# A change to a kernel

A Trainium2 kernel in Tile. Each change is traced through the code before it is run; then its result is given, and at the end why.

## The inputs

From the reference program:

~~~python
D_MODEL = 1024
BATCH = 1
SEQ = 512
DEPTH = 2
CHUNK = 64
EPS = 1e-6
CONV_W = 4
N_BRANCH = 4
BR_WIDTH = D_MODEL // 2
RG_BLOCKS = 8
RG_BLOCK = BR_WIDTH // RG_BLOCKS
RG_C = 8.0
SSD_HEAD_DIM = 64
SSD_HEADS = BR_WIDTH // SSD_HEAD_DIM
SSD_GROUPS = 2
SSD_HPG = SSD_HEADS // SSD_GROUPS
SSD_STATE = 128
SSD_XBC = BR_WIDTH + 2 * SSD_GROUPS * SSD_STATE
ML_HEADS = 4
ML_HEAD_DIM = BR_WIDTH // ML_HEADS
RET_HEADS = 4
RET_QK_DIM = 64
RET_V_DIM = BR_WIDTH // RET_HEADS
ROPE_BASE = 10000.0
IN_WIDTHS = (
    BR_WIDTH, BR_WIDTH,
    SSD_XBC, BR_WIDTH, SSD_HEADS,
    BR_WIDTH, BR_WIDTH, BR_WIDTH, BR_WIDTH, BR_WIDTH,
    ML_HEADS, ML_HEADS,
    RET_HEADS * RET_QK_DIM, RET_HEADS * RET_QK_DIM,
    BR_WIDTH, BR_WIDTH,
    N_BRANCH * D_MODEL,
)
W_IN = sum(IN_WIDTHS)
SPLIT_POINTS = tuple(int(v) for v in np.cumsum(IN_WIDTHS)[:-1])
kernel_name = 'hybrid_rglru_ssd_mlstm_retention_encoder'
_first_inputs = setup_inputs
_narrow_inputs = setup_inputs
~~~

The reference program's inputs, by name, type and shape:

~~~text
x: float32 [1, 512, 1024]
norm_g: float32 [2, 1024]
w_in: float32 [2, 1024, 10768]
a_conv_w: float32 [2, 4, 512]
a_conv_b: float32 [2, 512]
a_gate_a_w: float32 [2, 8, 64, 64]
a_gate_a_b: float32 [2, 512]
a_gate_x_w: float32 [2, 8, 64, 64]
a_gate_x_b: float32 [2, 512]
a_lambda: float32 [2, 512]
b_conv_w: float32 [2, 4, 1024]
b_conv_b: float32 [2, 1024]
b_dt_bias: float32 [2, 8]
b_a_log: float32 [2, 8]
b_d_skip: float32 [2, 8]
b_norm_g: float32 [2, 512]
c_i_bias: float32 [2, 4]
c_f_bias: float32 [2, 4]
c_norm_g: float32 [2, 512]
d_norm_g: float32 [2, 512]
w_branch: float32 [2, 4, 512, 1024]
w_out: float32 [2, 1024, 1024]
final_norm_g: float32 [1024]
~~~

## The kernel

This version passes the check below. Parts that the changes do not touch are left out, as marked.

~~~python
import math
from contextlib import ExitStack
import concourse.bass as bass
import concourse.tile as tile
from concourse import mybir
from concourse._compat import with_exitstack
F32 = mybir.dt.float32
F32R = mybir.dt.float32r
AF = mybir.ActivationFunctionType
ALU = mybir.AluOpType
AX = mybir.AxisListType
L = 2
S = 512
D = 1024
P = 128
NT = S // P
W = 512
EPS = 1e-6
KT = D // P
OFF = {}
_o = 0
for _n, _w in (("ax", 512), ("az", 512), ("xbc", 1024), ("bz", 512), ("dt", 8),
               ("cq", 512), ("ck", 512), ("cv", 512), ("co", 512), ("cz", 512),
               ("ci", 4), ("cf", 4), ("dq", 256), ("dk", 256), ("dv", 512),
               ("dz", 512), ("g", 4096)):
    OFF[_n] = _o
    _o += _w
BLOCKS = (
    [("cv", 1)]
    + [("ax", b) for b in range(2)]
    + [("xbc", b) for b in range(4)]
    + [("bz", None)]
    + [("cq", b) for b in range(2)]
    + [("ck", b) for b in range(2)]
    + [("az", b) for b in range(2)]
)
def plan():
    u = []
    def proj(name, b, w=256):
        for h in range(2):
            u.append(("in", OFF[name] + 256 * b, h))
    def merge(n):
        for b in range(4):
            proj("g", 4 * n + b)
            u.append(("br", n, 256 * b))
    def wide(*names):
        for name in names:
            for q in range(4):
                u.append(("in4", OFF[name], q))
    for name, b in BLOCKS:
        if b is None:
            wide(name)
        else:
            proj(name, b)
    merge(0)
    merge(1)
    wide("dq", "dv", "co", "cz", "dz")
    merge(2)
    merge(3)
    for q in range(4):
        u.append(("out4", 0, q))
    for b in range(2, 4):
        for h in range(2):
            u.append(("out", 256 * b, h))
    return u
PLAN = plan()
NU = len(PLAN)
WARM = 14
C_ID, C_TRI, C_MID, C_NEG, C_DE, C_CD, C_KD, C_N = (
    0, 128, 256, 384, 512, 516, 518, 522)
D_DM, D_DS, D_COS, D_SIN, D_N = 0, 512, 768, 1024, 1280
# ... lines 72 to 74 left out
def body(ctx, tc, x_in, wu, wz, ag, pp, br, fg, cst, cstd, out, xs, rows):
    nc = tc.nc
    mm, V, A, G = nc.tensor.matmul, nc.vector, nc.scalar, nc.gpsimd
    cp = ctx.enter_context(tc.tile_pool(name="cp", bufs=1))
    lp = ctx.enter_context(tc.tile_pool(name="lp", bufs=1))
    wp = ctx.enter_context(tc.tile_pool(name="wp", bufs=1))
    hp = ctx.enter_context(tc.tile_pool(name="hp", bufs=1))
    sp = ctx.enter_context(tc.tile_pool(name="sp", bufs=1))
    pm = ctx.enter_context(tc.tile_pool(name="pm", bufs=4, space=bass.MemoryType.PSUM))
    px = ctx.enter_context(tc.tile_pool(name="px", bufs=8 - 4, space=bass.MemoryType.PSUM))
    NH = 36
    NTR = 10
    NTM = 5
    uid = [0]
    def nm(s):
        uid[0] += 1
        return f"{s}_{uid[0]}"
    def heap(name, shape=(P, 512), dt=F32):
        return hp.tile(list(shape), dt, name=nm(name), tag="h", bufs=NH)
    def tran(name, shape=(P, 512), dt=F32):
        return hp.tile(list(shape), dt, name=nm(name), tag="t", bufs=NTR)
    def tmain(name, shape=(P, 512), dt=F32):
        return hp.tile(list(shape), dt, name=nm(name), tag="tm", bufs=NTM)
    def small(name, shape, bufs=2):
        return sp.tile(list(shape), F32, name=nm(name), tag=name, bufs=bufs)
    def psm(shape=(P, 512)):
        return pm.tile(list(shape), F32, name=nm("pm"), tag="pm")
    def psx(shape=(P, 512)):
        return px.tile(list(shape), F32, name=nm("px"), tag="px")
    def bc(ap, n):
        return ap.unsqueeze(len(ap.shape)).to_broadcast(list(ap.shape) + [n])
    def bc1(ap, n):
        sh = list(ap.shape)
        return ap.unsqueeze(1).to_broadcast([sh[0], n] + sh[1:])
    c = cp.tile([P, C_N], F32, name="cst_sb")
# ... lines 110 to 113 left out
    prm = [cp.tile([P, G_N], F32, name=f"pp{l}") for l in range(L)]
    brd = [cp.tile([P, 32], F32, name=f"br{l}") for l in range(L)]
    xt = {}
    def load(dst, src):
        tc.keep_in_program_order(nc.sync.dma_start(dst, src))
    def load_x(src, t, h, q=None):
        xt[t, h] = heap("x")
        tc.keep_in_program_order((q or nc.sync).dma_start(
            xt[t, h], src[t * P:(t + 1) * P, h * 512:(h + 1) * 512]))
    ones = cp.tile([P, P], F32, name="ones")
    mhalf = cp.tile([P, 4], F32, name="mhalf")
    phalf = cp.tile([P, 1], F32, name="phalf")
    ptiny = cp.tile([P, 1], F32, name="ptiny")
    pscale = cp.tile([P, 1], F32, name="pscale")
    cd = cp.tile([P, D_N], F32, name="cstd_sb")
    sD = cp.tile([P, 2, 2, P], F32, name="sD")
    ng0 = cp.tile([P, KT], F32, name="ng0")
    junk1 = cp.tile([P, 1], F32, name="junk1")
    with tc.high_priority():
        load_x(x_in, 0, 0)
        load_x(x_in, 0, 1, nc.scalar)
# ... lines 135 to 138 left out
        G.memset(mhalf, -0.5)
        warm = psx([P, P])
        for _ in range(WARM):
            mm(warm, ones, ones, start=True, stop=True)
    agw0 = heap("agw")
    def late_loads():
        load(prm[0], pp[0])
        load(c[:, P:], cst[:, P:])
        load(agw0, ag[0])
        load(cd, cstd)
        for l in range(1, L):
            load(prm[l], pp[l])
            load(brd[l], br[l:l + 1, :].to_broadcast([P, 32]))
        G.memset(sD, 0.0)
        G.memset(phalf, 0.5)
        G.memset(ptiny, 1e-17)
        G.memset(pscale, 20.0 * math.log(2.0))
    class Stream:
        def __init__(self):
            self.nxt = 0
            self.ready = {}
            self.raw = []
        def load(self):
            i = self.nxt
            self.nxt += 1
            l, r = divmod(i, NU + 2)
            with tc.high_priority():
                if r < 2:
                    n = 4 * 272
                    src = wz[l, r]
                else:
                    n = 1024
                    src = wu[l * NU + r - 2]
                if i < 2:
                    raw = wp.tile([P, n], F32, name=nm("wr"), tag=("wh", "wl")[i], bufs=4)
                else:
                    raw = wp.tile([P, n], F32, name=nm("wr"), tag="wr", bufs=3)
                load(raw, src)
                if i < 5:
                    self.raw.append(raw)
                    return
                self.split(i, raw)
        def split(self, i, raw):
            with tc.high_priority():
                n = raw.shape[1]
                hi = wp.tile([P, n], F32R, name=nm("wh"), tag="wh", bufs=4)
                lo = wp.tile([P, n], F32R, name=nm("wl"), tag="wl", bufs=4)
                h = A.copy(hi, raw)
                if i < 4:
                    fence["A"] = tc.keep_in_program_order(h)
            self.ready[i] = (hi, lo)
            if i >= 5:
                self.low(i, raw)
        def low(self, i, raw):
            with tc.high_priority():
                hi, lo = self.ready[i]
                d = V.tensor_tensor(lo, raw, hi.bitcast(F32), ALU.subtract)
                if i < 4:
                    fence["V"] = tc.keep_in_program_order(d)
        def get(self, i):
            while self.nxt < min(i + 5, L * (NU + 2)):
                self.load()
            return self.ready.pop(i)
    ws = Stream()
    upos = [0]
    def take(n):
        r = [ws.get(upos[0] + j) for j in range(n)]
        upos[0] += n
        return r
    jobs = []
    credit = [0.0]
    def pump(us):
        credit[0] = min(credit[0] + us, 6.0)
        with tc.issue_after(lastpm[0].ins):
            while jobs and credit[0] > 0:
                try:
                    credit[0] -= next(jobs[0][0]) / jobs[0][1]
                except StopIteration:
                    jobs.pop(0)
    lastpm = [None]
    def drain(job):
        while any(j[0] is job for j in jobs):
            for _ in jobs[0][0]:
                pass
            jobs.pop(0)
    def start(job, rate):
        jobs.append((job, rate))
        return job
    def mm3(ps, lh, ll, rh, rl, first, last):
        mm(ps, lh, rh, start=first, stop=False)
        mm(ps, lh, rl, start=False, stop=False)
        lastpm[0] = mm(ps, ll, rh, start=False, stop=last)
        return lastpm[0]
    def proj_T(acts, consume, nu=2):
        us = take(nu)
        for ct in range(2):
            ps = psm()
            n = 4 * nu
            for j in range(n):
                hi, lo = us[j // 4]
                o = (j % 4) * 256 + ct * P
                last = mm3(ps, hi[:, o:o + P], lo[:, o:o + P], acts[j][0], acts[j][1],
                           j == 0, j == n - 1)
            with tc.high_priority():
                consume(ct, ps)
            pump(0.65 * n)
        return last
    def proj_N(acts, consume, w=256, order=range(NT)):
        us = take(2)
        for t in order:
            ps = psm()
            for j in range(8):
                hi, lo = us[j // 4]
                o = (j % 4) * w
                s = slice(t * P, (t + 1) * P)
                mm3(ps[:, :w], acts[j][0][:, s], acts[j][1][:, s],
                    hi[:, o:o + w], lo[:, o:o + w], j == 0, j == 7)
            with tc.high_priority():
                consume(t, ps)
            pump(2.6)
    def proj_W(acts, consume):
        ps = [psm() for _ in range(NT)]
        for q in range(4):
            hi, lo = take(1)[0]
            for t in range(NT):
                s = slice(t * P, (t + 1) * P)
                for i in range(2):
                    j = 2 * q + i
                    o = slice(512 * i, 512 * i + 512)
                    mm3(ps[t], acts[j][0][:, s], acts[j][1][:, s], hi[:, o], lo[:, o], j == 0, j == 7)
                if q == 3:
                    with tc.high_priority():
                        consume(t, ps[t])
                if t % 2:
                    pump(2.6)
    def split(hi, lo, src, scale):
        A.activation(hi, src, AF.Copy, scale=scale)
        V.scalar_tensor_tensor(lo, src, scale, hi.bitcast(F32), ALU.mult, ALU.subtract)
    def pair(name):
        return heap(name + "h", dt=F32R), heap(name + "l", dt=F32R)
    def rsqrt(dst, src, mul, n):
        V.tensor_scalar(dst, src, mul, EPS, ALU.mult, ALU.add)
        G.tensor_tensor(dst, dst, mhalf[:, :n], ALU.pow)
    def transpose4(src, w=P):
        ps = psx()
        for j in range(4):
            nc.tensor.transpose(ps[:, j * P:(j + 1) * P], src[:, j * P:(j + 1) * P], ident)
        return ps
    def softplus(dst, v, shape):
# ... lines 288 to 290 left out
        V.scalar_tensor_tensor(m, v, -1.0, v, ALU.mult, ALU.max)
        A.activation(e, m, AF.Exp, scale=-1.0)
        V.tensor_scalar(m, e, 2.0, None, ALU.add)
        V.reciprocal(m, m)
# ... lines 295 to 302 left out
    def gate2(dst, z):
        A.activation(dst, z, AF.Tanh, scale=0.5)
        V.scalar_tensor_tensor(dst, dst, 1.0, z, ALU.add, ALU.mult)
    ssq = {}
    def square_sum(l, t, col, ap):
        junk = tran("sq")
        A.activation(junk[:, :ap.shape[1]], ap, AF.Square, accum_out=ssq[l][:, t, col:col + 1])
    def partial_sum(l, t):
        v = small("xp", [P, 1], 4)
        V.tensor_reduce(v, ssq[l][:, t, 0:2], AX.X, ALU.add)
        V.tensor_scalar(v, v, 1.0 / D, EPS, ALU.mult, ALU.add)
        return v
    def rstd_of(l, t, part):
        r = small("xr", [P, 1], 4)
        V.tensor_scalar(r, ssq[l][:, t, 2:3], 1.0 / D, part, ALU.mult, ALU.add)
        G.tensor_tensor(r, r, mhalf[:, :1], ALU.pow)
        return r
    def norm_scale(l, t, part):
        r = rstd_of(l, t, part)
        xn = [tmain("xn") for _ in range(2)]
        V.tensor_scalar(xn[0], xt[t, 0], r, None, ALU.mult)
        A.activation(xn[1], xt[t, 1], AF.Copy, scale=r)
        return xn
    def k4(ap):
        return ap.rearrange("p (k s) -> p k s", k=4)
    def norm_turn(l, t, xn, hn):
        for h in range(2):
            ps = transpose4(xn[h])
            o = (slice(None), slice(4 * h, 4 * h + 4), slice(t * P, (t + 1) * P))
            g = prm[l][:, G_NORM + 4 * h:G_NORM + 4 * h + 4]
            V.tensor_tensor(k4(xn[h]), k4(ps), bc(g, P), ALU.mult)
            A.copy(hn[0][o], k4(xn[h]))
            V.tensor_tensor(hn[1][o], k4(xn[h]), hn[0].bitcast(F32)[o], ALU.subtract)
    def head(hn):
        sq_ = ssq[0]
        r = {}
        xn = {}
        def squares(t):
            for h in range(2):
                junk = tran("sq")
                pin(A.activation(junk, xt[t, h], AF.Square, accum_out=sq_[:, t, 2 * h:2 * h + 1]))
        def factor(t):
            v = small("xp", [P, 1], 4)
            pin(V.tensor_scalar(v, sq_[:, t, 0:1], 1.0 / D, EPS, ALU.mult, ALU.add))
            r[t] = small("xr", [P, 1], 4)
            pin(V.tensor_scalar(r[t], sq_[:, t, 2:3], 1.0 / D, v, ALU.mult, ALU.add))
            pin(G.tensor_tensor(r[t], r[t], mhalf[:, :1], ALU.pow))
        def gains(t, h, ps):
            xn[t, h] = heap("xn") if t < 2 else tmain("xn")
            pin(V.tensor_tensor(k4(xn[t, h]), k4(ps), bc(ng0[:, 4 * h:4 * h + 4], P), ALU.mult))
        def turn0():
            dg = small("dg", [P, P], 1)
            pin(V.tensor_scalar(dg, ident, r[0], None, ALU.mult))
            pss = []
            for h in range(2):
                pss.append(psx())
                for j in range(4):
                    s = slice(j * P, (j + 1) * P)
                    pin(mm(pss[h][:, s], xt[0, h][:, s], dg, start=True, stop=True))
            return pss
        def scaled(t):
            xs_ = []
            for h in range(2):
                xs_.append(tran("xs"))
                if t == 2:
                    pin(V.tensor_scalar(xs_[h], xt[t, h], r[t], None, ALU.mult))
                else:
                    pin(A.activation(xs_[h], xt[t, h], AF.Copy, scale=r[t]))
            return xs_
        def turn(t, xs_):
            pss = []
            for h in range(2):
                pss.append(psx())
                for j in range(4):
                    s = slice(j * P, (j + 1) * P)
                    pin(nc.tensor.transpose(pss[h][:, s], xs_[h][:, s], ident))
            return pss
        def part(t, h, which):
            o = (slice(None), slice(4 * h, 4 * h + 4), slice(t * P, (t + 1) * P))
            if which == 0:
                fence["A"] = pin(A.copy(hn[0][o], k4(xn[t, h])))
            else:
                fence["V"] = pin(V.tensor_tensor(hn[1][o], k4(xn[t, h]), hn[0].bitcast(F32)[o], ALU.subtract))
        first = begin(0)
        use = first[2](0)
        bank = {}
        def plain(t, h):
            if h == 0:
                bank[t] = psm()
            for j in range(4):
                pin(mm(bank[t][:, :272], xn[t, h][:, j * P:(j + 1) * P], ws.raw[h][:, 272 * j:272 * j + 272],
                       start=h == 0 and j == 0, stop=h == 1 and j == 3))
        def three(t):
            ps = psm()[:, :272]
            s = slice(t * P, (t + 1) * P)
            for j in range(8):
                hi, lo = ws.ready[j // 4]
                o = slice((j % 4) * 272, (j % 4) * 272 + 272)
                xh, xl = hn[0][:, j, s], hn[1][:, j, s]
                pin(mm(ps, xh, hi[:, o], start=j == 0, stop=False))
                pin(mm(ps, xh, lo[:, o], start=False, stop=False))
                fence["PE"] = pin(mm(ps, xl, hi[:, o], start=False, stop=j == 7))
            return ps
# ... lines 406 to 414 left out
        for _ in range(3):
            ws.load()
        late_loads()
        def parts(t):
            for h in range(2):
                part(t, h, 0)
            for h in range(2):
                part(t, h, 1)
        squares(0)
        factor(0)
        p0 = turn0()
# ... lines 426 to 432 left out
        p1 = turn(1, scaled(1))
# ... lines 434 to 464 left out
        for _ in range(2):
# ... lines 466 to 468 left out
    def new_hn():
        return [hp.tile([P, KT, S], F32R, name=nm("hn"), tag=f"hn{j}", bufs=1) for j in range(2)]
    def load_gates(l):
        t = agw0 if l == 0 else tran("agw")
        if l > 0:
            nc.scalar.dma_start(t, ag[l])
        r = [hp.tile([P, 512], F32R, name=nm("ag"), tag="ag", bufs=2) for _ in range(2)]
        A.copy(r[0], t)
        V.tensor_tensor(r[1], t, r[0].bitcast(F32), ALU.subtract)
        return r
    def conv(ps, p, cw, cb):
        acc = heap("cv")
        A.activation(acc, ps, AF.Identity, scale=p[:, cw + 3:cw + 4], bias=p[:, cb:cb + 1])
        for k in range(1, 4):
            V.scalar_tensor_tensor(acc[:, k:], ps[:, :S - k], p[:, cw + 3 - k:cw + 4 - k],
                                   acc[:, k:], ALU.mult, ALU.add)
        return acc
# ... lines 486 to 488 left out
        for ct in range(4):
# ... lines 490 to 495 left out
        for ct in range(4):
# ... lines 497 to 510 left out
        for ct in range(4):
# ... lines 512 to 522 left out
        for ct in range(4):
            A.activation(qs[ct], qs[ct], AF.Exp, scale=-0.5, bias=pscale)
        yield 1.0
        for ct in range(4):
# ... lines 527 to 542 left out
    def small_gates(l, sm, na):
        a = lp.tile([P, NT, 12], F32, name=nm("a"), tag="a", bufs=1)
        dt_ = lp.tile([P, NT, 12], F32, name=nm("dt"), tag="dt", bufs=1)
# ... lines 546 to 549 left out
        ps = psx([P, 3, NT, 12])
# ... lines 551 to 553 left out
        ea = lp.tile([P, 2, NT, 8], F32, name=nm("ea"), tag="ea", bufs=1)
        A.activation(ea, ps[:, 0:2, :, 0:8], AF.Exp)
        fcs = lp.tile([P, 2, NT, 4], F32, name=nm("fcs"), tag="fcs", bufs=1)
        V.tensor_copy(fcs, ps[:, 0:2, :, 8:12])
        am = lp.tile([P, NT, 12], F32, name=nm("am"), tag="am", bufs=1)
# ... lines 559 to 570 left out
        for t in range(NT):
            s = slice(t * P, (t + 1) * P)
            mm(psB[:, s], a[:, t, 0:8], mid, start=True, stop=True)
            mm(psC[:, s], a[:, t, 8:12], mid, start=True, stop=True)
        rB, rC = tran("rB", [8, 512]), tran("rC", [4, 512])
        A.copy(rB, psB)
        nc.sync.dma_start(rows[l, 0:8], rB)
        V.tensor_tensor(rC, psC, mT, ALU.subtract)
        nc.sync.dma_start(rows[l, 8:12], rC)
        mk = small("mk", [4, NT, 4])
        mTv = mT.rearrange("h (t s) -> h t s", s=P)
        V.tensor_tensor(mk, mTv[:, :, P - 1:P].to_broadcast([4, NT, 4]),
                        bc1(c[0:4, C_KD:C_KD + 4], NT), ALU.mult)
        ps = psx([P, 2, NT, 4])
        mm(ps[:, 0], ones[0:4, :], mk, start=True, stop=True)
        for t in range(NT):
            nc.tensor.transpose(ps[:, 1, t, :], mT[:, t * P:(t + 1) * P], ident[0:4, 0:4])
# ... lines 588 to 592 left out
        em = lp.tile([P, NT, 4], F32, name=nm("em"), tag="em", bufs=1)
        A.activation(em, mtok, AF.Exp, scale=-1.0)
        V.tensor_tensor(fcs[:, 0], fcs[:, 0], mend[:, 0:NT, :], ALU.add)
        V.tensor_tensor(fcs[:, 0], fcs[:, 0], mtok, ALU.subtract)
        V.tensor_tensor(fcs[:, 1], fcs[:, 1], mend[:, 0:NT, :], ALU.add)
        V.tensor_tensor(fcs[:, 1], fcs[:, 1], mend[:, 1:, :], ALU.subtract)
        V.tensor_scalar(fcs, fcs, 0.0, None, ALU.min)
        A.activation(fcs, fcs, AF.Exp)
        return a, dt_, ea, fcs, am, em
    def parameters(l):
        p, b = prm[l], brd[l]
        agt = load_gates(l)
        half = lp.tile([P, 52], F32, name=nm("half"), tag="half", bufs=1)
# ... lines 606 to 609 left out
        ksp = lp.tile([P, 4], F32, name=nm("ksp"), tag="ksp", bufs=1)
# ... lines 611 to 613 left out
        km2 = lp.tile([P, 4], F32, name=nm("km2"), tag="km2", bufs=1)
        V.tensor_scalar(km2, ksp, -8.0, None, ALU.mult)
        V.tensor_scalar(ksp, ksp, 4.0, None, ALU.mult)
        na = lp.tile([P, 8], F32, name=nm("na"), tag="na", bufs=1)
# ... lines 618 to 621 left out
    def behind(e):
        return tc.issue_after(fence[e].ins)
    def begin(l):
        b = brd[l]
        sm = lp.tile([P, NT, 16], F32, name=nm("sm"), tag="sm", bufs=1)
        v1 = []
        for t in range(NT):
            v1.append(heap("v1", [P, 4, 129]))
            tc.keep_in_program_order(G.memset(v1[t][:, :, 128:129], 1.0))
        def use_v(blk):
            def f(t, ps):
                if blk == 0:
                    d = V.tensor_tensor(sm[:, t, :], ps[:, 256:272], b[:, 0:16], ALU.add)
                h = A.copy(v1[t][:, 2 * blk:2 * blk + 2, 0:128],
                           ps[:, 0:256].rearrange("p (h d) -> p h d", d=P))
                if l == 0 and blk == 0:
                    pin(d), pin(h)
                elif blk == 0:
                    fence["V"], fence["A"] = d, h
            return f
        return sm, v1, use_v
    def layer(l, hn, first=None):
        p, b = prm[l], brd[l]
        if l == 0:
            sm, v1, use_v = first
            with behind("A"), behind("V"), behind("PE"):
                ws.split(4, ws.raw[4])
                ws.low(4, ws.raw[4])
                proj_N(hn, use_v(1), order=(2, 3, 0, 1))
        else:
            sm, v1, use_v = begin(l)
            proj_N(hn, use_v(0), 272)
            proj_N(hn, use_v(1))
        with behind('A'), behind('V'):
            half, agt, ksp, km2, na = parameters(l)
        xcs = [None] * 4
        for blk in range(2):
            def use_ax(ct, ps, blk=blk):
                k = 2 * blk + ct
                xcs[k] = conv(ps, p, G_ACW + 4 * k, G_ACB + k)
            last = proj_T(hn, use_ax)
            if blk == 0:
                with tc.issue_after(last.ins):
                    a, dt_, ea, fcs, am, em = small_gates(l, sm, na)
        jA = start(branch_a(l, xcs, agt, ksp, km2), 0.3)
        hA = xcs
        xbc = [None] * 8
        for blk in range(4):
            def use_xbc(ct, ps, blk=blk):
                k = 2 * blk + ct
                acc = conv(ps, half, 4 * k, 32 + k)
                t = tmain("th")
                A.activation(t, acc, AF.Tanh)
                V.scalar_tensor_tensor(acc, t, 1.0, acc, ALU.add, ALU.mult)
                xbc[k] = acc
            proj_T(hn, use_xbc)
        def finish(y, t, yT, gcol):
            ps = transpose4(y)
            s = slice(t * P, (t + 1) * P)
            for j in range(4):
                A.activation(yT[j][:, s], ps[:, j * P:(j + 1) * P], AF.Copy,
                             scale=half[:, gcol + j:gcol + j + 1])
        zB = [heap("zB") for _ in range(NT)]
        proj_W(hn, lambda t, ps: gate2(zB[t], ps))
        yB = [None] * 4
        jB = start(branch_b(l, b, xbc, zB, am, dt_, ea, yB, finish), 1.1)
        qT, kT = [None] * 4, [None] * 4
        for blk in range(2):
            def use_q(ct, ps, blk=blk):
                k = 2 * blk + ct
                qT[k] = heap("qT")
                A.copy(qT[k], ps)
            proj_T(hn, use_q)
        for blk in range(2):
            def use_k(ct, ps, blk=blk):
                k = 2 * blk + ct
                kT[k] = heap("kT")
                A.activation(kT[k], ps, AF.Copy, scale=float(P) ** -0.5)
            proj_T(hn, use_k)
        drain(jA)
        yA = [None] * 4
        for blk in range(2):
            def use_az(ct, ps, blk=blk):
                k = 2 * blk + ct
                z = heap("yA")
                gate2(z, ps)
                V.scalar_tensor_tensor(z, z, 0.5, hA[k], ALU.mult, ALU.mult)
                yA[k] = z
            proj_T(hn, use_az)
        md = [None] * KT
        mp = [None] * KT
        def merge(n, y):
            yT = []
            for k in range(4):
                h, q = pair("y")
                A.copy(h, y[k])
                V.tensor_tensor(q, y[k], h.bitcast(F32), ALU.subtract)
                yT.append((h, q))
            for blk in range(4):
                th = [None, None]
                def use_g(ct, ps):
                    th[ct] = tmain("tg")
                    A.activation(th[ct], ps, AF.Tanh, scale=0.5)
                def use_up(ct, ps, blk=blk):
                    k = 2 * blk + ct
                    if n == 0:
                        md[k] = heap("md")
                        V.scalar_tensor_tensor(md[k], th[ct], 1.0, ps, ALU.add, ALU.mult)
                        return
                    V.scalar_tensor_tensor(th[ct], th[ct], 1.0, ps, ALU.add, ALU.mult)
                    V.tensor_tensor(md[k], md[k], th[ct], ALU.add)
                    if n == 3:
                        mp[k] = pair("mp")
                        A.activation(mp[k][0], md[k], AF.Copy, scale=0.5)
                        V.scalar_tensor_tensor(mp[k][1], md[k], 0.5, mp[k][0].bitcast(F32),
                                               ALU.mult, ALU.subtract)
                proj_T(hn, use_g)
                proj_T(yT, use_up, 1)
        merge(0, yA)
        drain(jB)
        hC = []
        jC = start(branch_c(l, qT, kT, v1, am, fcs, em, hC), 0.4)
        merge(1, yB)
        qk = [None] * NT
        cos = cd[:, D_COS:D_COS + 256].rearrange("p (j t i) -> p j t i", j=2, t=NT)
        sin = cd[:, D_SIN:D_SIN + 256].rearrange("p (j t i) -> p j t i", j=2, t=NT)
        def use_qk(t, ps):
            r = heap("qk", [P, 8, 2, 32])
            u, v = tmain("ropeu", [P, 8, 2, 32]), tmain("ropev", [P, 8, 2, 32])
            for w, f in ((u, cos), (v, sin)):
                V.tensor_tensor(w.rearrange("p (j h) e i -> p j (h e) i", j=2),
                                ps.rearrange("p (j h i) -> p j h i", j=2, i=32),
                                f[:, :, t, :].unsqueeze(2).to_broadcast([P, 2, 8, 32]), ALU.mult)
            V.tensor_tensor(r[:, :, 0, :], u[:, :, 0, :], v[:, :, 1, :], ALU.subtract)
            V.tensor_tensor(r[:, :, 1, :], v[:, :, 0, :], u[:, :, 1, :], ALU.add)
            qk[t] = r
        proj_W(hn, use_qk)
        vD = [heap("vD") for _ in range(NT)]
        proj_W(hn, lambda t, ps: A.copy(vD[t], ps))
        drain(jC)
        yDr = []
        jD = start(branch_d(qk, vD, yDr), 0.35)
        tC = [heap("tC") for _ in range(NT)]
        def use_o(t, ps):
            A.activation(tC[t], ps, AF.Tanh, scale=0.5)
            V.scalar_tensor_tensor(hC[t], tC[t], 1.0, hC[t], ALU.add, ALU.mult)
        proj_W(hn, use_o)
        proj_W(hn, lambda t, ps: gate2(tC[t], ps))
        def finish_cd(y, z, yT, mul, gcol):
            for j in range(4):
                yT[j] = heap("yC")
            for q in range(2):
                for t in (2 * q, 2 * q + 1):
                    head_norm(y[t], z[t], mul)
                    yield 1.2
                if q:
                    for t in range(2):
                        finish(y[t], t, yT, gcol)
                    yield 2.4
            yield 1.2
            for t in range(2, NT):
                finish(y[t], t, yT, gcol)
            yield 2.4
        drain(jD)
        yC = [None] * 4
        jF = start(finish_cd(hC, tC, yC, 0.25 / P, 44), 1.0)
        tD = [heap("tD") for _ in range(NT)]
        proj_W(hn, lambda t, ps: gate2(tD[t], ps))
        drain(jF)
        yD = [None] * 4
# ... lines 792 to 794 left out
        merge(3, yD)
        src = x_in if l == 0 else xs
        for t in range(NT):
            for h in range(2):
                load_x(src, t, h)
        return mp
    def head_norm(y, z, mul):
        sq = tran("sq")
        A.activation(sq, y, AF.Square)
        ss = small("hs", [P, 4])
        V.tensor_reduce(ss, sq.rearrange("p (h d) -> p h d", d=P), AX.X, ALU.add)
        r = small("hr", [P, 4])
        rsqrt(r, ss, mul, 4)
        y3 = y.rearrange("p (h d) -> p h d", d=P)
        V.tensor_tensor(y3, y3, bc(r, P), ALU.mult)
        V.tensor_tensor(y, y, z, ALU.mult)
    def spread(l, h):
        r = tran("row", [P, NT, P])
        nc.sync.dma_start(r.rearrange("p t l -> p (t l)"), rows[l, h:h + 1, :].to_broadcast([P, 512]))
        return r
    def branch_b(l, b, xbc, zB, am, dt_, ea, yB, finish):
        BT, CT = xbc[4:6], xbc[6:8]
        xd, xdt, Bt = [], [], []
        for t in range(NT):
            s = slice(t * P, (t + 1) * P)
            ps = psx()
            for j in range(4):
                nc.tensor.transpose(ps[:, j * P:(j + 1) * P], xbc[j][:, s], ident)
            v = ps.rearrange("p (h d) -> p h d", d=64)
            xdt.append(heap("xdt"))
            V.tensor_tensor(xdt[t].rearrange("p (h d) -> p h d", d=64), v, bc(dt_[:, t, 0:8], 64), ALU.mult)
            xd.append(heap("xd"))
            V.tensor_tensor(xd[t].rearrange("p (h d) -> p h d", d=64), v, bc(b[:, 24:32], 64), ALU.mult)
            if t % 2:
                yield 2.6
        for q in range(2):
            ps = psx()
            for j in range(4):
                t, g = 2 * q + j // 2, j % 2
                nc.tensor.transpose(ps[:, j * P:(j + 1) * P], BT[g][:, t * P:(t + 1) * P], ident)
            Bt.append(heap("Bt"))
            A.copy(Bt[q], ps)
        for g in range(2):
            ps = psx()
            for t in range(NT):
                s = slice(t * P, (t + 1) * P)
# ... lines 841 to 843 left out
            M = []
            dend = small("dend", [P, NT, 4])
            row = spread(l, 4 * g)
            for e in range(4):
                h = 4 * g + e
                E = heap("E", [P, NT, P])
# ... lines 850 to 911 left out
    def branch_c(l, qT, kT, v1, am, fcs, em, hC):
        Ps, Ks = [], []
        row = spread(l, 8)
        for h in range(4):
            E = tran("EC", [P, NT, P])
# ... lines 917 to 979 left out
    def branch_d(qk, vD, ys):
# ... lines 981 to 983 left out
        for t in range(NT):
            s = slice(t * P, (t + 1) * P)
            ps = psx()
            for j in range(4):
                src = qk[t].rearrange("p h e i -> p (h e i)")
                nc.tensor.transpose(ps[:, j * P:(j + 1) * P], src[:, j * P:(j + 1) * P], ident)
            for j in range(2):
                A.copy(qT[j][:, s], ps[:, j * P:(j + 1) * P])
                A.copy(kT[j][:, s], ps[:, (2 + j) * P:(3 + j) * P])
            if t < NT - 1:
                kv = qk[t][:, 4:8].rearrange("p h e i -> p h (e i)")
                V.tensor_tensor(kv, kv, bc(c[:, C_DE:C_DE + 4], 64), ALU.mult)
            kd.append(qk[t][:, 4:8])
            yield 1.0
        qs = []
        for j in range(2):
            q = heap("dqs")
            V.tensor_tensor(q.rearrange("p (t l) -> p t l", l=P), qT[j].rearrange("p (t l) -> p t l", l=P),
                            bc1(cd[:, D_DS + j * P:D_DS + (j + 1) * P], NT), ALU.mult)
            qs.append(q)
        In = []
        for g in range(2):
            ps = [psx([P, NT, P]) for _ in range(2)]
            for t in range(NT):
                s = slice(t * P, (t + 1) * P)
                for i in range(2):
                    r = slice(64 * i, 64 * i + 64)
                    mm(ps[i][:, t], kT[g][r, s], qT[g][r, s], start=True, stop=True)
            for i in range(2):
                h = 2 * g + i
                i_ = heap("In", [P, NT, P])
                V.tensor_tensor(i_, ps[i], bc1(cd[:, D_DM + h * P:D_DM + (h + 1) * P], NT), ALU.mult)
                In.append(i_)
            yield 1.4
        for t in range(NT):
            s = slice(t * P, (t + 1) * P)
            ps = psx([P, 4, P])
            for h in range(4):
                mm(ps[:, h], In[h][:, t], vD[t][:, h * P:(h + 1) * P], start=h == 0, stop=t == 0 and h == 3)
            if t > 0:
                for g in range(2):
                    mm(ps[:, 2 * g:2 * g + 2], qs[g][:, s], sD[:, g].rearrange("p i d -> p (i d)"),
                       start=False, stop=g == 1)
            if t < NT - 1:
                pst = psx([P, 2, P])
                kv = kd[t].rearrange("p h e i -> p h (e i)")
                for h in range(4):
                    r = slice(64 * (h % 2), 64 * (h % 2) + 64)
                    mm(pst[r, h // 2], kv[:, h], vD[t][:, h * P:(h + 1) * P], start=True, stop=True)
                for i in range(2):
                    r = slice(64 * i, 64 * i + 64)
                    if t == 0:
                        V.tensor_copy(sD[r, :, i], pst[r])
                    else:
                        for g in range(2):
                            V.scalar_tensor_tensor(sD[r, g, i], sD[r, g, i], c[r, C_CD + g:C_CD + g + 1],
                                                   pst[r, g], ALU.mult, ALU.add)
            y = heap("yD")
            A.copy(y, ps.rearrange("p h d -> p (h d)"))
            ys.append(y)
            yield 1.2
    ssq[0] = cp.tile([P, NT, 3], F32, name="ssq0")
    hn2 = new_hn()
    hn = [(hn2[0][:, k], hn2[1][:, k]) for k in range(KT)]
    with tc.high_priority():
        first = head(hn2)
    for l in range(L):
        mp = layer(l, hn, first)
        ssq[l + 1] = cp.tile([P, NT, 3], F32, name=f"ssq{l + 1}")
        if l + 1 < L:
            hn2 = new_hn()
            hn = [(hn2[0][:, k], hn2[1][:, k]) for k in range(KT)]
        else:
            fgt = []
            for h in range(2):
                fgt.append(hp.tile([P, 512], F32, name=nm("fgt"), tag="ag", bufs=2))
                nc.scalar.dma_start(fgt[h], fg[:, h * 512:(h + 1) * 512].to_broadcast([P, 512]))
        xo, xo1, parts, turn = {}, {}, {}, []
        def use_out0(t, ps):
            V.tensor_tensor(xt[t, 0], xt[t, 0], ps, ALU.add)
            square_sum(l + 1, t, 0, xt[t, 0])
            if l + 1 == L:
                xo[t] = heap("xo")
                V.tensor_tensor(xo[t], xt[t, 0], fgt[0], ALU.mult)
        proj_W(mp, use_out0)
        for blk in range(1, 3):
            def use_out(t, ps, blk=blk):
# ... lines 1071 to 1075 left out
                if l + 1 == L:
                    if blk == 1:
                        xo1[t] = heap("xo")
                    o = slice(256 * (blk - 1), 256 * blk)
                    V.tensor_tensor(xo1[t][:, o], x_, fgt[1][:, o], ALU.mult)
                if blk == 1:
                    parts[t] = partial_sum(l + 1, t)
                    return
                if l + 1 < L:
                    for h in range(2):
                        nc.scalar.dma_start(xs[t * P:(t + 1) * P, h * 512:(h + 1) * 512], xt[t, h])
                    turn.append((l + 1, t, norm_scale(l + 1, t, parts[t]), hn2))
                else:
                    r = rstd_of(l + 1, t, parts[t])
                    A.activation(xo[t], xo[t], AF.Copy, scale=r)
                    V.tensor_scalar(xo1[t], xo1[t], r, None, ALU.mult)
                    rows_ = slice(t * P, (t + 1) * P)
                    nc.scalar.dma_start(out[rows_, 0:512], xo[t])
                    nc.sync.dma_start(out[rows_, 512:1024], xo1[t])
            proj_N(mp, use_out)
        if turn:
            norm_turn(*turn.pop())
def _constants(np):
# ... lines 1099 to 1107 left out
    for h in range(4):
        d[:, D_DM + h * P:D_DM + (h + 1) * P] = np.where(t >= s, np.exp(lg[h] * np.maximum(t - s, 0)), 0.0)
        c[:, C_DE + h] = np.exp(lg[h] * (P - 1 - i))
        r = slice(64 * (h % 2), 64 * (h % 2) + 64)
        o = D_DS + (h // 2) * P
        d[r, o:o + P] = np.exp(lg[h] * (t + 1))
# ... lines 1114 to 1118 left out
    for j, m in ((0, 1.0), (1, 0.125)):
        for o, f in ((D_COS, np.cos), (D_SIN, np.sin)):
            d[:, o + 128 * j:o + 128 * j + 128] = (m * f(ang)).reshape(NT, P, 32).transpose(1, 0, 2).reshape(P, 128)
    return c.astype(np.float32), d.astype(np.float32)
def kernel(**inputs):
    import numpy as np
    import concourse.bacc as bacc
    from concourse.bass_utils import run_bass_kernel_spmd
    I = {k: np.asarray(v) for k, v in inputs.items()}
    w_in, w_br, w_out = I["w_in"], I["w_branch"], I["w_out"]
    def tile_k(m):
        return m.reshape(-1, P, m.shape[1]).transpose(1, 0, 2).reshape(P, -1)
    wu = np.empty((L * NU, P, 1024), np.float32)
    wz = np.empty((L, 2, P, 4 * 272), np.float32)
    for l in range(L):
        for i, u in enumerate(PLAN):
            if u[0] == "in":
                m = w_in[l, 512 * u[2]:512 * u[2] + 512, u[1]:u[1] + 256]
            elif u[0] == "in4":
                m = w_in[l, 256 * u[2]:256 * u[2] + 256, u[1]:u[1] + 512]
            elif u[0] == "out4":
                m = w_out[l, 256 * u[2]:256 * u[2] + 256, u[1]:u[1] + 512]
            elif u[0] == "br":
                m = w_br[l, u[1], :, u[2]:u[2] + 256]
            else:
                m = w_out[l, 512 * u[2]:512 * u[2] + 512, u[1]:u[1] + 256]
            wu[l * NU + i] = tile_k(m)
        for h in range(2):
            rows = w_in[l, 512 * h:512 * h + 512]
            m = np.concatenate([rows[:, OFF["cv"]:OFF["cv"] + 256], rows[:, OFF["dt"]:OFF["dt"] + 8],
                                rows[:, OFF["cf"]:OFF["cf"] + 4], rows[:, OFF["ci"]:OFF["ci"] + 4]], axis=1)
            wz[l, h] = tile_k(m)
    ag = np.zeros((L, P, 4, P), np.float32)
    ga, gx = I["a_gate_a_w"], I["a_gate_x_w"]
    for ct in range(4):
# ... lines 1154 to 1156 left out
        ag[:, 64:P, ct, 64:P] = ga[:, 2 * ct + 1]
    ag = ag.reshape(L, P, 512)
    def cols(v):
        return v.reshape(L, -1, P).transpose(0, 2, 1)
    def swapped(v):
        return np.roll(cols(v), 64, axis=1)
    def taps(v):
        return v.reshape(L, 4, -1, P).transpose(0, 3, 2, 1).reshape(L, P, -1)
    pp = np.concatenate([cols(I["norm_g"]), taps(I["a_conv_w"]), cols(I["a_conv_b"]), cols(I["a_gate_a_b"]),
                         swapped(I["a_gate_x_b"]), cols(I["a_lambda"]), taps(I["b_conv_w"]), cols(I["b_conv_b"]),
                         cols(I["b_norm_g"]), cols(I["c_norm_g"]), cols(I["d_norm_g"])], axis=2)
    br = np.concatenate([I["b_dt_bias"], I["c_f_bias"], I["c_i_bias"], I["b_a_log"], I["b_d_skip"]], axis=1)
    arrays = {
        "x": I["x"].reshape(S, D), "wu": wu, "wz": wz, "ag": ag, "pp": pp, "br": br,
        "fg": I["final_norm_g"].reshape(1, D),
    }
    arrays["cst"], arrays["cstd"] = _constants(np)
    arrays = {k: np.ascontiguousarray(v) for k, v in arrays.items()}
    nc = bacc.Bacc("TRN2", target_bir_lowering=False, num_devices=1)
    args = [nc.dram_tensor(f"in_{k}_dram", v.shape, mybir.dt.from_np(v.dtype), kind="ExternalInput").ap()
            for k, v in arrays.items()]
    o = nc.dram_tensor("out_0_dram", (S, D), F32, kind="ExternalOutput").ap()
    with tile.TileContext(nc) as tc:
        with tc.tile_pool(name="dram", bufs=1, space=bass.MemoryType.DRAM) as dp:
            xs = dp.tile([S, D], F32, name="xs")
            rows = dp.tile([L, 12, S], F32, name="rows")
            body(tc, *args, o, xs, rows)
    r = run_bass_kernel_spmd(nc, [{f"in_{k}_dram": v for k, v in arrays.items()}], core_ids=[0])
    return r.results[0]["out_0_dram"].reshape(1, S, D)
~~~

## The check

Each version is built for the chip and then run in the instruction-level simulator with its race detector on. The run must end, and the outputs must be finite and agree with the reference within bounds. A version can fail by a data race, a semaphore race, a deadlock, NaN or inf, wrong values, a read of memory that it has not written, or a refusal by the build. The simulator fills memory that was never written with NaN and refuses most reads of bytes that still belong to an earlier tile. Tile gives a tile its slot at its first write; tiles of one tag take their slots in the order in which the code first writes them, while other ready work may be reordered; a deadlock over slots is found when the kernel is built.

## Change 1, to the kernel above

~~~diff
--- before.py
+++ after.py
@@ -34,6 +34,7 @@
     + [("ck", b) for b in range(2)]
     + [("az", b) for b in range(2)]
 )
+SEVEN = (2, 3)
 def plan():
     u = []
     def proj(name, b, w=256):
@@ -41,7 +42,11 @@
             u.append(("in", OFF[name] + 256 * b, h))
     def merge(n):
         for b in range(4):
-            proj("g", 4 * n + b)
+            if n in SEVEN:
+                for h in range(2):
+                    u.append(("in7", OFF["g"] + 256 * (4 * n + b), h))
+            else:
+                proj("g", 4 * n + b)
             u.append(("br", n, 256 * b))
     def wide(*names):
         for name in names:
@@ -177,7 +182,36 @@
                 if i < 5:
                     self.raw.append(raw)
                     return
+                if r >= 2 and PLAN[r - 2][0] == "in7":
+                    self.raw.append(raw)
+                    if PLAN[r - 2][2]:
+                        self.split7(i, *self.raw[-2:])
+                    return
                 self.split(i, raw)
+        def split7(self, i, r0, r1):
+            wt = [[wp.tile([P, 2, 4, P], F32R, name=nm(k), tag=k, bufs=4) for k in ("wh", "wl")] for _ in range(3)]
+            wt.insert(0, [wp.tile([P, 1, 4, P], F32R, name=nm(k), tag=k, bufs=1) for k in ("wah", "wal")])
+            a, b = (r.rearrange("p (i k c) -> p i k c", i=2, k=4) for r in (r0, r1))
+            wa, wb, ws_, wt_ = wt
+            def high(w, s):
+                A.copy(w[0], s)
+            def low(w, s):
+                V.tensor_tensor(w[1], s, w[0].bitcast(F32), ALU.subtract)
+            high(wa, a[:, 0:1])
+            high(wb, b)
+            low(wa, a[:, 0:1])
+            low(wb, b)
+            V.tensor_tensor(b[:, 1], a[:, 1], b[:, 1], ALU.add)
+            V.tensor_tensor(a[:, 1], a[:, 0], a[:, 1], ALU.subtract)
+            V.tensor_tensor(a[:, 0], b[:, 1], a[:, 0], ALU.subtract)
+            V.tensor_tensor(b[:, 0], b[:, 0], a[:, 0], ALU.subtract)
+            high(ws_, a)
+            high(wt_, b)
+            low(ws_, a)
+            low(wt_, b)
+            part = lambda w, j: (w[0][:, j], w[1][:, j])
+            self.ready[i - 1] = dict(A11=part(wa, 0), A12=part(wb, 0), A22=part(wb, 1))
+            self.ready[i] = dict(S1=part(wt_, 1), S2=part(ws_, 0), S3=part(ws_, 1), S4=part(wt_, 0))
         def split(self, i, raw):
             with tc.high_priority():
                 n = raw.shape[1]
@@ -224,10 +258,10 @@
     def start(job, rate):
         jobs.append((job, rate))
         return job
-    def mm3(ps, lh, ll, rh, rl, first, last):
-        mm(ps, lh, rh, start=first, stop=False)
-        mm(ps, lh, rl, start=False, stop=False)
-        lastpm[0] = mm(ps, ll, rh, start=False, stop=last)
+    def mm3(ps, lh, ll, rh, rl, first, last, **kw):
+        mm(ps, lh, rh, start=first, stop=False, **kw)
+        mm(ps, lh, rl, start=False, stop=False, **kw)
+        lastpm[0] = mm(ps, ll, rh, start=False, stop=last, **kw)
         return lastpm[0]
     def proj_T(acts, consume, nu=2):
         us = take(nu)
@@ -640,7 +674,7 @@
                     fence["V"], fence["A"] = d, h
             return f
         return sm, v1, use_v
-    def layer(l, hn, first=None):
+    def layer(l, hn, hn2, first=None):
         p, b = prm[l], brd[l]
         if l == 0:
             sm, v1, use_v = first
@@ -708,6 +742,43 @@
                 V.scalar_tensor_tensor(z, z, 0.5, hA[k], ALU.mult, ALU.mult)
                 yA[k] = z
             proj_T(hn, use_az)
+        bq = {}
+        def quarter(r, s):
+            return [[hn2[j][:, 4 * r + k, 256 * s:256 * s + 256] for k in range(4)] for j in range(2)]
+        t3 = []
+        def combine():
+            B = [[(slice(None), slice(4 * r, 4 * r + 4), slice(256 * s, 256 * s + 256)) for s in range(2)]
+                 for r in range(2)]
+            for n_ in ("T1", "T2", "T4"):
+                bq[n_] = [[], []]
+            for kk in range(2):
+                f = {}
+                for r in range(2):
+                    for s in range(2):
+                        o = (slice(None), slice(4 * r + 2 * kk, 4 * r + 2 * kk + 2), slice(256 * s, 256 * s + 256))
+                        f[r, s] = heap("bq", [P, 2, 256])
+                        V.tensor_tensor(f[r, s], hn2[0].bitcast(F32)[o], hn2[1].bitcast(F32)[o], ALU.add)
+                    yield
+                for d, x, y in (((0, 0), (0, 1), (0, 0)), ((0, 1), (1, 1), (0, 1)),
+                                ((1, 1), (1, 1), (0, 0)), ((1, 0), (1, 0), (1, 1))):
+                    V.tensor_tensor(f[d], f[x], f[y], ALU.subtract)
+                yield
+                t3.append(f[0, 1])
+                for n_, d, new in (("T1", (0, 0), tran), ("T2", (1, 1), tran), ("T4", (1, 0), heap)):
+                    h, q = (new(n_, [P, 2, 256], F32R) for _ in range(2))
+                    A.copy(h, f[d])
+                    V.tensor_tensor(q, f[d], h.bitcast(F32), ALU.subtract)
+                    for k in range(2):
+                        bq[n_][0].append(h[:, k])
+                        bq[n_][1].append(q[:, k])
+                yield
+        def in_place():
+            with tc.high_priority():
+                for kk in range(2):
+                    o = (slice(None), slice(2 * kk, 2 * kk + 2), slice(256, 512))
+                    A.copy(hn2[0][o], t3[kk])
+                    V.tensor_tensor(hn2[1][o], t3[kk], hn2[0].bitcast(F32)[o], ALU.subtract)
+            bq["T3"] = quarter(0, 1)
         md = [None] * KT
         mp = [None] * KT
         def merge(n, y):
@@ -717,6 +788,9 @@
                 A.copy(h, y[k])
                 V.tensor_tensor(q, y[k], h.bitcast(F32), ALU.subtract)
                 yT.append((h, q))
+            tail = None
+            if n == SEVEN[0]:
+                in_place()
             for blk in range(4):
                 th = [None, None]
                 def use_g(ct, ps):
@@ -735,8 +809,70 @@
                         A.activation(mp[k][0], md[k], AF.Copy, scale=0.5)
                         V.scalar_tensor_tensor(mp[k][1], md[k], 0.5, mp[k][0].bitcast(F32),
                                                ALU.mult, ALU.subtract)
-                proj_T(hn, use_g)
-                proj_T(yT, use_up, 1)
+                if n not in SEVEN:
+                    proj_T(hn, use_g)
+                    proj_T(yT, use_up, 1)
+                    continue
+                tail = seven(th, tail, yT, use_up)
+            if n in SEVEN:
+                tail()
+        def evac():
+            return tc.high_priority()
+        def seven(th, tail, yT, use_up):
+            w = {}
+            for d in take(2):
+                w.update(d)
+            for ct in range(2):
+                th[ct] = tmain("tg")
+            q = [t.rearrange("p (i s) -> p i s", i=2) for t in th]
+            X = psx([P, 256])
+            def product(ps, a, b, first):
+                for k in range(4):
+                    mm3(ps, w[a][0][:, k], w[a][1][:, k], bq[b][0][k], bq[b][1][k],
+                        first and k == 0, k == 3, skip_group_check=True)
+                pump(1.3)
+            product(X, "A11", "B11", True)
+            with evac():
+                A.copy(q[0][:, 0], X)
+            if tail:
+                tail()
+            product(X, "S2", "T2", False)
+            with evac():
+                A.copy(q[0][:, 1], X)
+            Y = psm([P, 2, 256])
+            product(Y[:, 0], "A12", "B21", True)
+            with evac():
+                V.tensor_tensor(q[0][:, 0], q[0][:, 0], Y[:, 0], ALU.add)
+            product(Y[:, 1], "S1", "T1", True)
+            with evac():
+                A.copy(q[1][:, 1], Y[:, 1])
+            product(X, "S3", "T3", False)
+            with evac():
+                V.tensor_tensor(q[1][:, 1], q[1][:, 1], X, ALU.add)
+            u = take(1)[0]
+            def up(ct):
+                ps = psm()
+                for j in range(4):
+                    o = j * 256 + ct * P
+                    mm3(ps, u[0][:, o:o + P], u[1][:, o:o + P], yT[j][0], yT[j][1], j == 0, j == 3)
+                return ps
+            p0 = up(0)
+            pump(2.6)
+            product(Y[:, 1], "S4", "B22", False)
+            with evac():
+                V.tensor_tensor(q[0][:, 1], q[0][:, 1], Y[:, 1], ALU.add)
+                A.activation(th[0], th[0], AF.Tanh, scale=0.5)
+                use_up(0, p0)
+            product(X, "A22", "T4", False)
+            with evac():
+                A.activation(q[1][:, 0], X, AF.Tanh, scale=0.5)
+                A.activation(q[1][:, 1], q[1][:, 1], AF.Tanh, scale=0.5)
+            def rest():
+                p1 = up(1)
+                with evac():
+                    use_up(1, p1)
+                pump(2.6)
+            return rest
         merge(0, yA)
         drain(jB)
         hC = []
@@ -761,12 +897,18 @@
         drain(jC)
         yDr = []
         jD = start(branch_d(qk, vD, yDr), 0.35)
+        steps = combine()
+        bq.update(B11=quarter(0, 0), B21=quarter(1, 0), B22=quarter(1, 1))
         tC = [heap("tC") for _ in range(NT)]
         def use_o(t, ps):
             A.activation(tC[t], ps, AF.Tanh, scale=0.5)
             V.scalar_tensor_tensor(hC[t], tC[t], 1.0, hC[t], ALU.add, ALU.mult)
         proj_W(hn, use_o)
+        for _ in range(4):
+            next(steps, None)
         proj_W(hn, lambda t, ps: gate2(tC[t], ps))
+        for _ in steps:
+            pass
         def finish_cd(y, z, yT, mul, gcol):
             for j in range(4):
                 yT[j] = heap("yC")
@@ -1048,7 +1190,7 @@
     with tc.high_priority():
         first = head(hn2)
     for l in range(L):
-        mp = layer(l, hn, first)
+        mp = layer(l, hn, hn2, first)
         ssq[l + 1] = cp.tile([P, NT, 3], F32, name=f"ssq{l + 1}")
         if l + 1 < L:
             hn2 = new_hn()
@@ -1132,6 +1274,10 @@
     wz = np.empty((L, 2, P, 4 * 272), np.float32)
     for l in range(L):
         for i, u in enumerate(PLAN):
+            if u[0] == "in7":
+                m = w_in[l, 512 * u[2]:512 * u[2] + 512, u[1]:u[1] + 256]
+                wu[l * NU + i] = m.reshape(4, P, 2, P).transpose(1, 2, 0, 3).reshape(P, 1024)
+                continue
             if u[0] == "in":
                 m = w_in[l, 512 * u[2]:512 * u[2] + 512, u[1]:u[1] + 256]
             elif u[0] == "in4":
~~~

### Trace

1. The hunks in order.
- `SEVEN = (2, 3)` and `merge` in `plan()`: the g units of merges 2 and 3 become `"in7"`. The unit count is unchanged.
- `Stream.load` and `split7`: two `wr` raws become `wa` (new tags `wah`/`wal`, bufs 1) and three `wh`/`wl` pairs. The raws are rewritten in place.
- `mm3` passes `**kw`.
- `layer` takes `hn2`.
- `quarter`, `combine` and `in_place`: `bq` tiles in tags `h` and `t`, and a rewrite of part of `hn2`.
- `merge`: `tail`, and a call of `seven(th, tail, yT, use_up)` in place of two `proj_T` calls.
- `seven`: X in `px`, Y and the `up` results in `pm`, `th` in tag `tm`.
- Call sites of `combine`, and the host packing of `in7`.

2. Host packing. `m.reshape(4, P, 2, P).transpose(1, 2, 0, 3)` gives partition, ct, k, column. The view `"p (i k c) -> p i k c"` with i=2, k=4 matches it. The first raw holds A11 and A21, the second holds A12 and A22. This agrees with `self.ready`, where A12 and A22 come from `wb`.

3. Are the combined weights right? `b[:,1] = a1 + b1` is A21+A22 = S1. `a1 = a0 - a1` is A11-A21 = S3. `a0 = b1 - a0` is S1-A11 = S2. `b0 = b0 - a0` is A12-S2 = S4. The dict takes S1 from `wt_` 1, S4 from `wt_` 0, S2 from `ws_` 0 and S3 from `ws_` 1. The `high`/`low` reads of the original `b` and `a[:, 0:1]` stand before the overwrites, so the tracked dependencies keep them. This agrees.

4. Are the T's right? f00 becomes B12-B11 = T1, then f01 becomes B22-B12 = T3, then f11 becomes B22-T1 = T2, then f10 becomes B21-T2. The last is the negated Winograd T4, so adding A22·T4 yields U3-P4. The results are q00 = P1+P2, q01 = P1+P6+P5+P3, q11 = P5+U3 and q10 = U3-P4. The algebra is right.

5. Unit indices. For a block at stream index i, `get(i)` loads up to i+4, so i+1 is loaded and `split7` has set both `ready[i]` and `ready[i+1]` before the pop. `self.raw[-2:]` at h=1 is the pair just appended. `raw[4]` of the first layer keeps its index, because appends only come later.

6. Weight slots. A block needs wb, ws, wt and the br unit: four of four. The next block's wb waits for a release, which comes from products already in the recorded program. `wah` with one buffer waits for the early A11 product. The br tile of block b is read again in `rest`, after the next block's A11 product, which uses only `wah`; S2', which needs `wh`, finds three slots freed by the previous block. No cycle is visible here.

7. PSUM. X gets `start=True` on its first matmul only, and later products start with `first=False`. The Trainium skill's PSUM page says a matmul without `first_mm` adds where the bit is set, so X accumulates. Y[:,1] starts after Y[:,0] is complete. That start clears the bank's bits but not its data, so the later vector read of Y[:,0] still sees the product, and `S4` adds to Y[:,1], whose bits are set by then. `up` uses other tiles. This holds.

8. `in_place` writes chunks 0..3, columns 256:512, which is B12. The products afterwards use B11, B21, B22 and T3. The last full use of `hn`, the tD `proj_W`, is written earlier in the code. The hidden lines 792 to 794 hold the merge 2 call, and nothing printed contradicts that order.

9. Which `th` does the deferred tail use? In `merge` each trip runs `th = [None, None]` and then defines `use_up(ct, ps, blk=blk)`. Only `blk` is bound as a default. In the body, `V.scalar_tensor_tensor(th[ct], th[ct], 1.0, ps, ALU.add, ALU.mult)` takes `th` from the enclosing `merge` scope, as a variable looked up at the call. The `th` parameter of `seven` is a different name binding and does not reach `use_up`.

10. Run merge 2 by hand. At blk 0, `th` is list L0. `seven` fills L0 with two `tg` tiles. `use_up(0, p0)` runs inside this trip and reads L0[0], after its tanh. `th[1]` of L0 is given its tanh by the two last activations. `rest` is returned as `tail`, with `use_up(1, p1)` not yet called.

11. At blk 1, `th = [None, None]` rebinds the variable to L1. `seven` first runs `th[ct] = tmain("tg")` for both ct, so L1[1] is a fresh tile. `product(X, "A11", "B11", True)` and `A.copy(q[0][:, 0], X)` follow, the latter touching only L1[0]. Then `if tail: tail()` calls the blk 0 `use_up(1, p1)`. Its `blk` is 0, so k = 1, but its `th[1]` is L1[1].

12. Has L1[1] been written by then? Its first intended writer is `A.copy(q[1][:, 1], Y[:, 1])`, which stands later in `seven`, after the S1 product. The only other writers of `q[1]` are later still. With n = 2 the `n == 0` branch is not taken, so the instruction reads all 512 columns of L1[1] as its first access. The same instruction is also the tile's first write, so the slot is taken there. It is one of the five `tm` slots and holds bytes of an earlier tile such as `ropeu` or `th`.

13. Could program order or a dependency repair this? The read is in the recorded instruction itself, so no schedule puts a writer of L1[1] before it; the later `A.copy` is ordered after it. L0[1], with the right gate, is never read. The product would also go into `md[1]`, so the values would be wrong even if the read were allowed. Blocks 2 and 3 repeat this. Only the final `tail()` after the loop finds the right list.

14. Remaining places. `head_norm`'s `sq` still has two `t` slots beside the eight held by T1 and T2. `wah` and `wal` add 4 KiB, and the total cannot be formed with lines left out. Heap demand around `branch_d` is partly hidden, and no cycle follows from the printed lines.

15. Weighing. The algebra, the PSUM flags and the weight slots hold. The late-bound `th` in the deferred `use_up` is certain on every schedule, and is met in layer 0 at block 1 of merge 2. The simulator refuses a read of another tile's bytes, or of unwritten bytes, by this vector instruction. Wrong values or NaN would only come after that. The forecast is a refused read of a tile that was not yet written.

Verdict before the run: it reads memory that it has not written, or goes out of bounds (chance of passing: 3 in 100).

### Result

The version read memory that it had not written, or went out of bounds.

~~~text
RuntimeError: Attempt to read data for sbuf tensor tg_828_4354 (id: 661) accessed memory that's potentially conflicting with
  - ropev_623_3298 (line 102, id: 496)
~~~

## Trying a fix

Steps 9 to 13 found this. `tg_828_4354` (id 661) is the later block's unwritten `th[1]`, read by the deferred `use_up`; `ropev_623_3298` (id 496, line 102) owned those bytes earlier. Binding `th` beside `blk` gives each deferred call its own list.

~~~diff
--- before.py
+++ after.py
@@ -797,5 +797,5 @@
                     th[ct] = tmain("tg")
                     A.activation(th[ct], ps, AF.Tanh, scale=0.5)
-                def use_up(ct, ps, blk=blk):
+                def use_up(ct, ps, blk=blk, th=th):
                     k = 2 * blk + ct
                     if n == 0:
~~~

The default holds the list object, which `seven` fills in place, so the deferred call reads the tile that received its tanh. Two blocks then keep at most four `tg` tiles live in five `tm` slots, and the late read waits only for the A22 product, earlier on TensorE. Hidden lines, the seven-product sums and the heap slots may still hide a second fault, but the build had already passed. A pass is likely. Chance of passing: 83 in 100.

The patched version passed the check.

The run confirms the repair in the simulator; the patched version was not run on a chip. The binding cures the fault, adds no ordering beyond the real data dependency and gives up no part of the change. The forecast's "waits only for the A22 product" is false: the late read also needs the `up(1)` matmuls and the tanh of `q[1][:, 1]`. `use_g` looks `th` up late too, but is called within its own trip, so nothing there needs mending.

## Why change 1 failed

The deciding rule is Python's late lookup of a closure variable, seen in the code. In the kernel before the change the same closure was safe, because `proj_T` called it within its own trip, before `th` was rebound.

By the code a chip would be harmed: block 0's `up` result, multiplied by one plus stale bytes instead of by one plus the gate, would be added to `md[1]` (not run).

The trace in hindsight. The forecast was right. Steps 9 to 12 decided it: the lookup of `th`, then the order of `tail()` before the first write of the new `th[1]`. Step 6 is false where it says the A11 product "uses only `wah`": `product` reads both `w[a][0]` and `w[a][1]`, so `wah` and `wal`. Its slot argument survives, since `wal` is also outside the four `wh`/`wl` slots. Step 6's "already in the recorded program" does not hold in code order: `get(i)` loads up to `i + 4`, the next block's second raw, so that block's `split7` is written before the products that release its slots. Step 7 is false where it calls the vector read of `Y[:, 0]` later than the start of `Y[:, 1]`: in `seven` that read is written before `product(Y[:, 1], "S1", "T1", True)`; its conclusion survives. Steps 8 and 14 rested partly on left-out lines, for the place of merge 2 and for heap demand. The patched version differs only in the binding, so the algebra, PSUM flags and slots of steps 3 to 7 did not fail the check there.

To carry over. When a change defers a callback defined in a loop into a later trip, check every outer name it reads: a name rebound before the call, whose own trip's value the callback needs, must be held for it, for example by a default at definition or an argument. Otherwise the callback takes the later trip's tiles, here before they were written.
